# A change to a kernel

A Trainium2 kernel in Tile. Each change is traced through the code before it is run; then its result is given, and at the end why.

## The inputs

From the reference program:

~~~python
D_MODEL = 1024
BATCH = 1
SEQ = 256
DEPTH = 2
A_HEADS = 16
A_KV_HEADS = 4
A_HEAD_DIM = 64
A_REP = A_HEADS // A_KV_HEADS
IDX_HEADS = 8
IDX_DIM = 64
IDX_TOPK_MAX = 256
Q_BLOCK = 128
A_Q = A_HEADS * A_HEAD_DIM
A_KV = A_KV_HEADS * A_HEAD_DIM
A_IN = A_Q + 2 * A_KV + IDX_HEADS * IDX_DIM + IDX_DIM + IDX_HEADS
A_SPLITS = (A_Q, A_Q + A_KV, A_Q + 2 * A_KV, A_Q + 2 * A_KV + IDX_HEADS * IDX_DIM,
            A_Q + 2 * A_KV + IDX_HEADS * IDX_DIM + IDX_DIM)
B_HEADS = 4
B_DK = D_MODEL // 2 // B_HEADS
B_DV = D_MODEL // B_HEADS
B_GATE_RANK = 16
B_GATE_TAU = 16.0
B_CHUNK = 64
B_QK = B_HEADS * B_DK
B_V = B_HEADS * B_DV
B_IN = 2 * B_QK + 2 * B_V + B_GATE_RANK
B_SPLITS = (B_QK, 2 * B_QK, 2 * B_QK + B_V, 2 * B_QK + 2 * B_V)
D_FF = 4 * D_MODEL
ROPE_THETA = 500000.0
ROT_DIM = A_HEAD_DIM // 4
LN_EPS = 1e-5
RMS_EPS = 1e-6
DN_ALPHA = (2 * DEPTH) ** 0.25
DN_BETA = (8 * DEPTH) ** -0.25
N_A_LAYERS = (DEPTH + 1) // 2
N_B_LAYERS = DEPTH // 2
DEPTH_2 = 1
def setup_inputs(seed=0):
    out = dict(first_inputs(seed))
    for name, value in second_inputs(seed + 1).items():
        if name != "x":
            out[name + "_2"] = value
    return out
def setup_inputs(seed=0):
    import zlib
    import numpy as np
    out = dict(_drawn_inputs(seed))
    spreads = {}
    factors = {'b_b_a': 4.426,
     'b_g_norm': 8.0,
     'b_fgt_2': 32.856,
     'lam_q1_2': 4.431,
     'lam_k1_2': 3.186,
     'lam_k2_2': 2.822,
     'diff_norm_2': 2.768,
     'b_glu_2': 7.302,
     'conv_dw_b_2': 3.971,
     'conv_ln_g_2': 2.797,
     'conv_ln_b_2': 8.0,
     'b_gate_2': 8.0,
     'ffn_dw_b_2': 3.892}
    for name, (base, spread) in spreads.items():
        noise = np.random.default_rng([zlib.crc32(name.encode()), seed]).standard_normal(out[name].shape)
        drawn = base * np.exp(spread * noise) if base else spread * noise
        out[name] = __import__('jax').numpy.asarray(drawn.astype(out[name].dtype))
    for name, factor in factors.items():
        out[name] = (out[name] * factor).astype(out[name].dtype)
    return out
~~~

## The kernel

This version passes the check below. Parts that the changes do not touch are left out, as marked.

~~~python
import math
from contextlib import ExitStack
import numpy as np
import concourse.bass as bass
import concourse.tile as tile
from concourse import mybir
F32 = mybir.dt.float32
F32R = mybir.dt.float32r
BF16 = mybir.dt.bfloat16
I32 = mybir.dt.int32
U32 = mybir.dt.uint32
AF = mybir.ActivationFunctionType
ALU = mybir.AluOpType
AX = mybir.AxisListType
PSUM = bass.MemoryType.PSUM
P = 128
NT = 2
NEG = -1.0e30
GONE = -3.0e38
ALPHA = 4 ** 0.25
SLOTS, SPARE, ROWS_AFTER = 8, 2, 12
MEMORY_AT = 2
ALONE = (2, 2)
LAST = (2, 3)
PHASES = (5.0, 5.2, 5.2, 5.4, 5.4, 5.4, 5.4, 5.4)
# ... lines 26 to 32 stand in the diff
ENOUGH, SPLIT_PRIO, LAZY_PRIO = 2, 15, 1200
N_SMALL = 4 * 31 + 4 + 8 + 12 + 32 + 44 * 3 + 44
# ... lines 35 to 41 stand in the diff
def shape_constants():
    j = np.arange(P)[:, None]
    i = np.arange(P)[None, :]
    c = np.zeros((P, C_N), np.float32)
    c[:, C_ID:C_ID + P] = (i == j)
    c[:, C_MC + P:C_MC + 2 * P] = np.where(i <= j, 0.0, NEG)
    a = np.zeros((P, A_N), np.float32)
    a[:, A_IF:A_IF + 8] = (np.float32(500000.0) ** (-np.arange(0, 16, 2, dtype=np.float32) / np.float32(16)))[None]
    b = np.zeros((P, B_N), np.float32)
    same = (i // 64) == (j // 64)
    b[:, B_CH:B_CH + P] = ((j <= i) & same) / 16.0
    b[:, B_SF:B_SF + P] = ((j > i) & same) / 16.0
    for n, s in enumerate(LEVELS):
        if s:
            m = ((i // (2 * s)) == (j // (2 * s))) & ((i // s) % 2 == 1) & ((j // s) % 2 == 0)
        else:
            m = i == j
        b[:, B_LV + n * P:B_LV + (n + 1) * P] = m
    d = np.zeros((P, D_N), np.float32)
# ... lines 61 to 66 stand in the diff
        self.ready = None
class Take:
    def __init__(self, res, n=1):
        self.res, self.n = res, n
class Slots:
    def __init__(self, n):
        self.free = [0.0] * n
class Task(Event):
    def __init__(self, gen, prio, t, name):
        super().__init__()
        self.gen, self.prio, self.t, self.name = gen, prio, t, name
        self.own, self.engine, self.pending = t, None, None
    def since(self, engine):
        return self.own if engine == self.engine else self.t
    def wait(self, t):
        self.own, self.t = max(self.own, t), max(self.t, t)
TABLES = {AF.Exp: 0, AF.Tanh: 0, AF.Ln: 1, AF.Sin: 2}
class Flow:
    OWN = 0.08
    BIAS, BULK = 0.001, 20
    LATENCY = dict(pe=0.3, act=0.25, dve=0.3, pool=0.06, sp=0.0)
    def __init__(self):
        self.clock = dict(pe=0.0, dve=0.0, act=0.0, pool=0.0, sp=0.0, dma=0.0)
        self.tasks, self.cur, self.table = [], None, 0
    def spawn(self, gen, prio=None, name=""):
        c = self.cur
        task = Task(gen, c.prio if prio is None else prio, c.t if c else 0.0, name)
        self.tasks.append(task)
        self.step(task)
        return task
    def step(self, task):
        outer, self.cur = self.cur, task
        try:
            task.pending = next(task.gen)
        except StopIteration:
            task.ready = task.t
            self.tasks.remove(task)
        self.cur = outer
    def op(self, engine, cost, latency=None):
        task = self.cur
        end = max(self.clock[engine], task.since(engine)) + cost
        self.clock[engine] = end
        task.own = end + (self.OWN if engine in ("dve", "act") else 0.0)
        task.engine = engine
        task.t = max(task.t, end + (self.LATENCY[engine] if latency is None else latency))
    def signal(self, event):
        event.ready = self.cur.t
    def put(self, slots):
        slots.free.append(self.cur.t)
    def run(self):
        while self.tasks:
            moved = True
            while moved:
                moved = False
                for task in sorted(self.tasks, key=lambda x: x.prio):
                    p = task.pending
                    if isinstance(p, Take) and len(p.res.free) >= p.n:
                        p.res.free.sort()
                        task.wait(p.res.free[p.n - 1])
                        del p.res.free[:p.n]
                    elif isinstance(p, Event) and p.ready is not None:
                        task.wait(p.ready)
                    else:
                        continue
                    self.step(task)
                    moved = True
                    break
            best = None
            for n, task in enumerate(self.tasks):
                e = task.pending
                if isinstance(e, str):
                    prio = task.prio
                    if e == "bulk":
                        e, prio = "pe", prio + self.BULK
                    key = (max(task.since(e), self.clock[e]) + self.BIAS * prio, prio, n)
                    if best is None or key < best[0]:
                        best = key, task
            if best is None:
                if not self.tasks:
                    return
# ... lines 147 to 200 left out
class Build:
# ... lines 202 to 214 left out
    def bank(self, shape):
        yield Take(self.banks)
        return self.ps.tile(list(shape), F32, tag="w", name=self.nm("w"))
# ... lines 218 to 263 left out
    def high_parts(self):
        for u in self.order:
            yield u
            for p in u.parts:
# ... lines 268 to 273 left out
                self.act.copy(p.hi, raw)
                self.flow.signal(p.hi_done)
    def low_parts(self):
        for u in self.order:
            for p in u.parts:
                yield p.hi_done
                yield "dve"
                self.dve.tensor_tensor(p.lo, u.raw[p.sl], p.hi.bitcast(F32), op=ALU.subtract)
# ... lines 282 to 344 left out
    def split(self, hi, lo, src, scale=None):
        yield "act"
        if scale is None:
            self.act.copy(hi, src)
            yield "dve"
            self.dve.tensor_tensor(lo, src, hi.bitcast(F32), op=ALU.subtract)
        else:
            self.act.activation(hi, src, AF.Copy, scale=scale)
            yield "dve"
            self.dve.scalar_tensor_tensor(lo, src, scale, hi.bitcast(F32), op0=ALU.mult, op1=ALU.subtract)
    def transposes(self, src, cols):
        pt = yield from self.bank([P, len(cols), P])
        yield "pe"
        for n, c in enumerate(cols):
            self.pe.transpose(pt[:, n, :], src[:, c:c + P], self.ident)
        return pt
    def half_to_fm(self, src, i, dst, tk):
        pt = yield from self.bank([P, 4, P])
        n = 4 // PIECES
        subs = []
        for c in range(0, 4, n):
            yield "pe"
            for x in range(c, c + n):
                self.pe.transpose(pt[:, x, :], src[:, i * 512 + x * P:i * 512 + (x + 1) * P], self.ident)
# ... lines 369 to 373 left out
    def to_fm(self, src, hi, lo, sl, n, scale=None):
        for c in range(0, n, 4):
            m = min(4, n - c)
            pt = yield from self.transposes(src, [(c + i) * P for i in range(m)])
            yield from self.split(hi[:, c:c + m, sl], lo[:, c:c + m, sl], pt, scale)
            self.drop()
    def rstd(self, out, ss, scale, eps):
        n = _free(ss)
        yield "dve"
        self.dve.tensor_scalar(ss, ss, scale, eps, op0=ALU.mult, op1=ALU.add)
        yield "pool"
        self.pool.tensor_tensor(out, ss, self.mhalf[:, 0:1].to_broadcast([P, n]) if n > 1 else self.mhalf[:, 0:1],
# ... lines 386 to 388 left out
    def small(self, tag, n, bufs=1):
        return self.tiny.tile([P, n], F32, tag=tag, name=self.nm(tag), bufs=bufs)
# ... lines 391 to 425 left out
    def ln_residual(self, t, h, accs, first_done, kg, kb, split=True):
        st = self.tiny.tile([P, 2, 6], F32, tag=f"lnst{t}", name=self.nm("lnst"), bufs=1)
        mv = self.small(f"lnmv{t}", 2)
        r = self.small(f"lnr{t}", 1)
# ... lines 430 to 433 left out
        def late():
# ... lines 435 to 441 left out
            def half(i):
                sl = slice(i * 512, i * 512 + 512)
                yield "dve"
                self.dve.scalar_tensor_tensor(h[:, sl], h[:, sl], mv[:, 0:1], g[:, sl], op0=ALU.subtract, op1=ALU.mult)
# ... lines 446 to 473 left out
    def mlp(self, t, i, accs, first_done):
# ... lines 475 to 493 left out
        for f in range(9):
# ... lines 495 to 498 left out
            if f > 0:
# ... lines 500 to 512 left out
                if m.used[g] == NT:
# ... lines 514 to 543 left out
    def rope_tables(self):
# ... lines 545 to 556 left out
        for t in range(NT):
# ... lines 558 to 561 left out
        self.dve.tensor_scalar(n, n, 12582912.0, 12582912.0, op0=ALU.add, op1=ALU.subtract)
        rest = 2 * math.pi
        for i in range(4):
            if i < 3:
                e = 2.0 ** (math.floor(math.log2(rest)) - 7)
                cc = math.floor(rest / e) * e
            else:
                cc = float(np.float32(rest))
            rest -= cc
            self.dve.scalar_tensor_tensor(w, n, -cc, w, op0=ALU.mult, op1=ALU.add)
# ... lines 572 to 578 left out
        for t in range(NT):
# ... lines 580 to 585 left out
    def rotate(self, out, src, t, scaled, heads):
        yield self.rope_done
        tab = self.rope[t][1 if scaled else 0]
        c = tab[:, 0:1, :].to_broadcast([P, heads, 8])
        s = tab[:, 1:2, :].to_broadcast([P, heads, 8])
# ... lines 591 to 598 left out
        tt(out[:, :, 0:8], w[0], w[1], op=ALU.subtract)
        tt(out[:, :, 8:16], w[2], w[3], op=ALU.add)
    def masked_exp(self, logits, nk, bias, ss):
# ... lines 602 to 604 left out
        lg = yield from self.bank([P, 2, 256])
        yield "pe"
        logits(lg)
        yield "dve"
        for i in range(2):
            self.dve.tensor_tensor_reduce(p[:, i, :nk], lg[:, i, :nk], bias[i], 1.0, GONE, ALU.add, ALU.max, mx[:, i:i + 1])
# ... lines 611 to 613 left out
        for i in range(2):
            self.act.activation(p[:, i, :nk], p[:, i, :nk], AF.Exp, bias=nm[:, i:i + 1], accum_out=ss[i])
        return p
    def soft_chain(self, logits, nk, bias, ss, pv):
        p = yield from self.masked_exp(logits, nk, bias, ss)
        yield from self.prob_pv(p, nk, pv)
        self.give(self.prk)
    def prob_pv(self, p, nk, pv):
        k = nk // P
        pt = yield from self.bank([P, 2, k, P])
        yield "pe"
        for i in range(2):
            for c in range(k):
                self.pe.transpose(pt[:, i, c, :], p[:, i, c * P:(c + 1) * P], self.ident)
        pT = yield from self.take(self.pTk)
        yield "act"
        self.act.copy(pT[:, :, :k, :], pt)
# ... lines 631 to 634 left out
    def normalize(self, o, ov, ss, heads, d):
        yield "dve"
        self.dve.reciprocal(ss, ss)
        self.dve.tensor_tensor(o.rearrange("p (h d) -> p h d", d=d), ov,
                               ss.rearrange("p (h o) -> p h o", o=1).to_broadcast([P, heads, d]), op=ALU.mult)
        self.drop()
    def causal(self, t):
        nk = P * (t + 1)
        return self.C[:, C_MC + 2 * P - nk:C_MC + 2 * P], nk
# ... lines 644 to 652 left out
    def layer_a(self, t, h, xT, first_done):
        pA = self.pA
        nk = P * (t + 1)
# ... lines 656 to 660 left out
        sc = pA.tile([P, 256], F32, name=f"score{t}")[:, :nk]
        bias = pA.tile([P, 256], F32, name=f"bias{t}")[:, :nk]
        cb, _ = self.causal(t)
        def index_part(pp, c0, heads):
# ... lines 665 to 667 left out
            self.act.activation(dst[:, :, 16:], src[:, :, 16:], AF.Copy, scale=0.125)
            yield from self.rotate(dst, src, t, True, heads)
            if heads == 3:
                src = pp[:, 192:256].rearrange("p (h d) -> p h d", d=64)
                yield "act"
                self.act.copy(ik[:, 0:1, 16:], src[:, :, 16:])
# ... lines 674 to 677 left out
        def select(parts):
# ... lines 679 to 683 left out
            self.act.copy(iqT, pt)
# ... lines 685 to 687 left out
            self.act.copy(self.ikT[:, t * P:(t + 1) * P], pt[:, 0, :])
# ... lines 689 to 692 left out
            for a in range(2):
                for i in range(2):
                    rl = yield from self.take(self.prk)
                    r = rl[:, 0:512].rearrange("p (a b) -> p a b", b=256)[:, :, :nk]
                    lg = yield from self.bank([P, 2, 256])
                    yield "pe"
                    for m in range(2):
                        self.pe.matmul(lg[:, m, :nk], iqT[i * 64:i * 64 + 64, 2 * a + m, :],
                                       self.ikT[i * 64:i * 64 + 64, :nk], start=True, stop=True)
                    yield "act"
                    self.act.activation(r, lg[:, :, :nk], AF.Relu)
                    self.drop()
                    yield "dve"
                    for m in range(2):
                        hd = 4 * a + 2 * m + i
                        self.dve.scalar_tensor_tensor(sc, r[:, m, :], iw[:, hd:hd + 1], cb if hd == 0 else sc,
                                                      op0=ALU.mult, op1=ALU.add)
                    self.give(self.prk)
            m8 = self.small(f"m8{t}", 8)
# ... lines 712 to 724 left out
        sel = self.spawn(select(parts))
# ... lines 726 to 728 left out
        def kv_part(pp):
# ... lines 730 to 732 left out
            self.act.copy(kd[:, :, 0, 16:], src[:, :, 16:])
            self.act.copy(v, pp[:, 256:512])
# ... lines 735 to 740 left out
            self.act.copy(self.kT[:, :, t * P:(t + 1) * P], pt)
# ... lines 742 to 745 left out
        def q_part(pp, half):
# ... lines 747 to 750 left out
            self.act.activation(dst[:, :, 16:], src[:, :, 16:], AF.Copy, scale=0.125)
# ... lines 752 to 756 left out
            self.act.copy(qT[:, 4 * half:4 * half + 4, :], pt)
# ... lines 758 to 764 left out
        def attend(half):
            yield qs[half]
            yield sel
# ... lines 768 to 770 left out
            ss = self.small(f"ss{t}{half}", 8)
            chains = []
            for g in (2 * half, 2 * half + 1):
                for i in range(2):
                    slot = [4 * (g % 2) + 2 * m + i for m in range(2)]
                    def logits(lg, g=g, i=i):
                        for m in range(2):
                            self.pe.matmul(lg[:, m, :nk], qT[i * 64:i * 64 + 64, 2 * g + m, :],
                                           self.kT[i * 64:i * 64 + 64, g, :nk], start=True, stop=True)
# ... lines 780 to 784 left out
                    chains.append(self.spawn(self.soft_chain(logits, nk, [bias] * 2, [ss[:, n:n + 1] for n in slot], pv)))
# ... lines 786 to 804 left out
    def log_sigmoid(self, e, z):
        yield "act"
        self.act.activation(e, z, AF.Abs)
        self.act.activation(e, e, AF.Exp, scale=-1.0)
        self.act.activation(e, e, AF.Ln, bias=1.0)
        yield "dve"
        self.dve.scalar_tensor_tensor(e, z, 0.0, e, op0=ALU.min, op1=ALU.subtract)
# ... lines 812 to 832 left out
    def layer_b(self, t, xT, first_done):
# ... lines 834 to 838 left out
        def r_part(pps, i0):
            i = i0
            for pp in pps:
# ... lines 842 to 844 left out
                self.act.activation(G[:, sl], pp[:, 0:n], AF.Tanh, scale=0.5)
# ... lines 846 to 853 left out
            self.dve.tensor_tensor(g3, g3, self.gn.rearrange("p (o b) -> p o b", o=1).to_broadcast([P, 2, 256]), op=ALU.mult)
        def gates(pz, r):
# ... lines 856 to 859 left out
            self.act.copy(al[:, 0:16], pz)
# ... lines 861 to 867 left out
            self.pe.transpose(pt[0:17, :], al, self.ident)
            alT = pB.tile([17, P], F32, name=f"alT{t}")
            yield "act"
            self.act.copy(alT, pt[0:17, :])
# ... lines 872 to 888 left out
            self.act.copy(bT, pb)
# ... lines 890 to 908 left out
        def qk_part(pp, which):
# ... lines 910 to 914 left out
            self.act.activation(tm, pp, AF.Copy, scale=128 ** -0.5 if which == 0 else 1.0)
# ... lines 916 to 918 left out
            self.act.copy(fm["qk"[which]], pt)
# ... lines 920 to 932 left out
        def levels(par):
            qT, kT, at = fm["q"], fm["k"], fm["a"]
            lq, lk, d = self.lv[par]
            for n, s in list(enumerate(LEVELS))[par::2]:
                yield Take(self.lvk[par])
                if s:
                    ref = half(bT, s, 0)[:, :, s - 1:s].to_broadcast([P, 256 // s, s])
                    yield "dve"
                    self.dve.tensor_tensor(half(d, s, 1), half(bT, s, 1), ref, op=ALU.subtract)
                    self.dve.tensor_tensor(half(d, s, 0), ref, half(bT, s, 0), op=ALU.subtract)
# ... lines 943 to 946 left out
                    self.dve.tensor_tensor(half(lk, s, 0), half(kT, s, 0), half(d, s, 0), op=ALU.mult)
                    a, b = lq, lk
                else:
                    a, b = qT, kT
# ... lines 951 to 957 left out
                self.dve.copy_predicated(at, m.bitcast(U32).to_broadcast([P, 4, P]), pa)
# ... lines 959 to 973 left out
        def v_part(pp, which):
            yield "act"
            self.act.copy(v[:, which * 512:which * 512 + 512], pp)
# ... lines 977 to 979 left out
        def state_steps():
            for x in vs + [qk[1], gt]:
                yield x
            for c in range(2):
# ... lines 984 to 990 left out
                for hp in range(2):
# ... lines 992 to 997 left out
                    if S[c] is None:
                        yield "act"
                        self.act.copy(new[:, 2 * hp:2 * hp + 2, :], pu)
# ... lines 1001 to 1022 left out
        ssq, r4 = self.small(f"ssq{t}", 4), self.small(f"r4{t}", 4)
# ... lines 1024 to 1076 left out
    def warm(self):
        z = self.tiny.tile([P, P], BF16, name="zeros")
# ... lines 1079 to 1146 left out
    def pre_norm(self, tag, x, key, dst, evs=None, z=None):
# ... lines 1148 to 1151 left out
        ss, r = self.small(f"pns{tag}", 2), self.small(f"pnr{tag}", 1)
        def first(i):
# ... lines 1154 to 1157 left out
            self.act.activation(z[:, sl], x[:, sl], AF.Square, scale=1 / 32, accum_out=ss[:, i:i + 1])
# ... lines 1159 to 1173 left out
    def post_norm(self, t, x, accs, key, first_done, parts=2):
        ss, r = self.small(f"qns{t}", 2), self.small(f"qnr{t}", 1)
# ... lines 1176 to 1178 left out
            box["z"] = yield from self.take(self.b4, [P, 1024])
            box["g"] = yield from self.row(key)
        def first(i):
            sl = slice(i * 512, i * 512 + 512)
            yield begun
            if i == 0:
                yield first_done
            z, g = box["z"], box["g"]
            yield "act"
            self.act.activation(z[:, sl], accs[i], AF.Square, scale=1 / 32, accum_out=ss[:, i:i + 1])
            yield "dve"
            self.dve.tensor_tensor(z[:, sl], accs[i], g[:, sl], op=ALU.mult)
            self.drop()
        begun = self.spawn(start())
        early = self.spawn(first(0))
        def last(i):
            n = 1024 // parts
            sl = slice(i * n, i * n + n)
            yield "dve"
            self.dve.scalar_tensor_tensor(x[:, sl], box["z"][:, sl], r, x[:, sl], op0=ALU.mult, op1=ALU.add)
        def end(subs):
            for s in subs:
                yield s
            self.row_used(key)
            self.give(self.b4)
        def late():
            yield from first(1)
            yield early
            yield from self.rms(r, ss, 1e-6)
            subs = [self.spawn(last(i)) for i in range(parts)]
            self.spawn(end(subs))
            return subs
        return late()
    def open_right(self):
        a = self.a
        pm = self.pm = self.sub(self.es2, "pm", right=True)
        self.b4 = self.kind(pm, "b4", 11, [P, 4, 256])
        self.spawn(self.setup_second(), 5, "setup2")
    def open_left(self):
        pn = self.pn = self.sub(self.es2, "pn")
        self.tmk = self.kind(pn, "tm", 3, [P, 512])
        self.gtk = self.kind(pn, "gt", 3, [P, 4, 256])
        self.prk = self.kind(pn, "pr", 5, [P, 528])
        self.pTk = self.kind(pn, "pT", 2, [P, 2, 2, P])
        self.bk = self.kind(pn, "bias", 3, [P, 256])
        self.flow.signal(self.left_open)
    def setup_second(self):
        a, pm = self.a, self.pm
        sm = pm.tile([P, N_SMALL], F32, name="small")
        self.CD = pm.tile([P, D_N], F32, name="CD")
        self.bf, self.dn = pm.tile([P, 8], F32, name="bf"), pm.tile([P, P], F32, name="dn")
        lam = pm.tile([P, 256], F32, name="lam")
        for dst, k in ((sm, "small"), (self.CD, "const_d")):
            yield "pool"
            self.pool.dma_start(dst, a[k])
        for dst, k in ((self.bf, "b_fgt"), (self.dn, "diff_norm"), (lam, "lam")):
            yield "sp"
            self.spread(dst, a[k])
        self.flow.cur.wait(self.flow.cur.t + MARGIN)
        o, v = 0, {}
        for k, n in (("cw", 124), ("cb", 4), ("bglu", 8), ("sw", 12), ("bgate", 32), ("fw", 132), ("fb", 44)):
            v[k] = sm[:, o:o + n]
            o += n
        self.v2 = v
        yield "dve"
        for k in (v["cw"], v["bgate"], v["bglu"][:, 4:8]):
            self.dve.tensor_scalar(k, k, 0.5, None, op0=ALU.mult)
        lambda_init = 0.8 - 0.6 * math.exp(-0.3 * 0)
        self.dve.tensor_scalar(self.dn, self.dn, 1.0 - lambda_init, None, op0=ALU.mult)
        lam = lam.rearrange("p (a b) -> p a b", b=64)
        ls, self.nlam = self.small("ls", 2), self.small("nlam", 1)
        for i in range(2):
            self.dve.tensor_tensor(lam[:, 2 * i, :], lam[:, 2 * i, :], lam[:, 2 * i + 1, :], op=ALU.mult)
        self.dve.tensor_reduce(ls, lam[:, 0:4:2, :], axis=AX.X, op=ALU.add)
        yield "act"
        self.act.activation(ls, ls, AF.Exp)
        yield "dve"
        self.dve.scalar_tensor_tensor(self.nlam, ls[:, 1:2], lambda_init, ls[:, 0:1], op0=ALU.subtract, op1=ALU.subtract)
        self.gl = pm.tile([P, 4, 286], F32, tag="gl", name="gl", bufs=1)
        self.xs = pm.tile([P, 4, 258], F32, tag="xs", name="xs", bufs=1)
# ... lines 1259 to 1265 stand in the diff
        s1 = self.column_unit
        def s2(w, n0, n=512, k_tot=8):
            return self.unit_list([(w, k0, n0, n) for k0 in range(0, k_tot, 4)], 2)
        r = s2("w_in", 1024) + s2("w_in", 2560, 260) + s2("w_in", 2820, 260)
        r += [s1("w_in", n0) for n0 in MIX_COLS]
        for n in BRANCHES:
            for hb in range(2):
                r += [s1("w_gate", n * 1024 + hb * 512 + q * 256) for q in range(2)]
                r += self.unit_list([(f"w_branch{n}", 0, hb * 512, 512)], 1, 2)
        r += self.unit_list(self.wide_units("w_out", 8), 2)
        r += s2("w_xkv", 0) + s2("w_xq", 0) + s2("w_xkv", 512)
        r += self.unit_list(self.wide_units("w_xo", 4), 2)
        for f in range(12):
            if f < FFN_ALONE:
                for k0 in (0, 4):
                    rows = a["w_up"][k0 * P:(k0 + 4) * P, :].rearrange("(c p) n -> p c n", p=P)
                    r.append((("w_up", k0, f * 256), tuple(rows[:, :, n0 + f * 256:n0 + f * 256 + 256] for n0 in (0, 2816)), 2, 1))
            elif f < 11:
                r += [s1("w_up", f * 256), s1("w_up", 2816 + f * 256)]
            if f > 0:
                r.append((("w_down", f - 1), a["w_down"][(f - 1) * 256:f * 256, :].rearrange("(c p) n -> p c n", p=P), 2, 1))
        return r
    def second(self, t, x, outs):
        tk = self.tok(t)
        hT = self.xt
        dst = [y[:, :, tk] for y in hT]
        yield from self.pre_norm(t, x, "norm_mix_pre", dst, outs)
        self.flow.signal(self.hT_done[t])
        if t == 0:
            self.av, self.fv = (yield from self.take(self.b4, [P, 2, 512])), (yield from self.take(self.b4, [P, 2, 512]))
        def value(pp, dst, n, done):
            yield "act"
            self.act.copy(dst, pp[:, 0:n])
            if n == _free(pp):
                self.drop()
            else:
                self.spawn(self.forget_gates(t, pp[:, n:n + 8]), name=f"fg{t}")
            if done:
                self.flow.signal(done)
        for n0, n, to, done in ((1024, 512, self.av[:, t, :], self.v_done[0][t]), (2560, 260, self.fv[:, t, 0:260], None),
                                (2820, 252, self.fv[:, t, 260:512], self.v_done[1][t])):
            pp = yield from self.bank([P, 260 if n < 512 else 512])
            yield from self.s2(pp, hT, tk, "w_in", n0)
            self.spawn(value(pp, to, n, done))
        self.phase(5, t)
        yield self.mixed_done[0]
        m = self.mixT
        fd = Event()
        accs = []
        for _ in range(2):
            accs.append((yield from self.bank([P, 512])))
        pn = self.post_norm(t, x, accs, "norm_mix_post", fd)
        yield from self.s2_wide(accs, lambda k: (m[0][k // 4][:, k % 4, tk], m[1][k // 4][:, k % 4, tk]), tk, "w_out", 8,
                                self.mixed_done, first_done=fd)
        self.seen["w_out"] = self.seen.get("w_out", 0) + 1
        if self.seen["w_out"] == 2:
            self.give(*[self.b4] * 4)
        evs = yield from pn
        yield from self.pre_norm(t, x, "norm_x_pre", dst, evs)
        self.phase(6, t)
        accs, fd, wide = yield from self.cross(t)
        pn = self.post_norm(t, x, accs, "norm_x_post", fd)
        yield from wide
        evs = yield from pn
        yield from self.pre_norm(t, x, "norm_ffn_pre", dst, evs)
        self.flow.signal(self.hf_done[t])
    def s1_unit(self, w, n0, sink):
        pp = yield from self.bank([P, 2, 256])
        for i in range(2):
            p = yield from self.half(i, w, 0, n0, high=True)
            yield from self.columns_by_half(pp[:, i, :], p, self.xt, slice(0, P), 8)
            self.used(p)
        return self.spawn(sink(pp))
    def columns(self):
        yield self.left_open
        for t in range(NT):
            yield self.hT_done[t]
        v, gl, xs = self.v2, self.gl, self.xs
        a = self.a
        def copy(dst, b, scale=None, done=None):
            def sink(pp):
                yield "act"
                if scale is None:
                    self.act.copy(dst[:, 2 * b:2 * b + 2, :], pp)
                else:
                    self.act.activation(dst[:, 2 * b:2 * b + 2, :], pp, AF.Copy, scale=scale)
                self.drop()
                if done:
                    self.flow.signal(done)
            return sink
        def heads(n0, fn):
# ... lines 1357 to 1359 left out
            for b in range(2):
                for i, (dst, m0, scale) in enumerate(((q, n0, 0.125), (k, n0 + 512, None))):
                    yield from self.s1_unit("w_in", m0 + b * 256, copy(dst, b, scale, evs[b][i]))
                if b == 0:
                    tasks = [self.spawn(fn(t, q, k, evs), 5 + t, f"{fn.__name__}{t}") for t in range(NT)]
# ... lines 1365 to 1378 left out
        def glu_g(ca, b, first):
            def sink(pp):
                th = yield from self.take(self.tmk, [P, 2, 256])
                yield "act"
                for i in range(2):
                    c = 2 * b + i
                    self.act.activation(th[:, i, :], pp[:, i, :], AF.Tanh, bias=v["bglu"][:, 4 + c:5 + c], scale=0.5)
# ... lines 1386 to 1409 left out
        for b in range(2):
            sc = yield from self.take(self.tmk, [P, 2, 256])
            e = yield from self.s1_unit("w_in", 5128 + b * 256, copy(sc, 0))
# ... lines 1413 to 1416 left out
        for b in range(2):
            es.append((yield from self.s1_unit("w_in", 4616 + b * 256, copy(sb, b))))
        self.spawn(self.short_branch(acc, sb, shorts, es), 12, "short")
        for n in BRANCHES:
            for hb in range(2):
                gt = yield from self.take(self.gtk)
                evs = []
                for q in range(2):
                    c0 = n * 8 + hb * 4 + q * 2
                    def sink(pp, c0=c0, q=q, gt=gt):
                        yield "act"
                        for i in range(2):
                            self.act.activation(gt[:, 2 * q + i, :], pp[:, i, :], AF.Tanh, scale=0.5,
# ... lines 1430 to 1451 left out
    def conv_branch(self, acc, convs):
# ... lines 1453 to 1456 left out
        sub = [self.spawn(self.conv_norm(t, acc, br, cl)) for t in range(NT)]
# ... lines 1458 to 1462 left out
    def conv_norm(self, t, acc, br, cl):
        pt = yield from self.bank([P, 512])
        yield "pe"
        for c in range(4):
            self.pe.transpose(pt[:, c * P:(c + 1) * P], acc[:, c, self.tok(t)], self.ident)
        st, mv, r = self.small(f"cst{t}", 6), self.small(f"cmv{t}", 2), self.small(f"cr{t}", 1)
# ... lines 1469 to 1474 left out
        self.dve.scalar_tensor_tensor(z, pt, mv[:, 0:1], cl[:, 0:512], op0=ALU.subtract, op1=ALU.mult)
# ... lines 1476 to 1479 left out
        self.act.activation(th, z, AF.Tanh, scale=0.5)
# ... lines 1481 to 1497 left out
        e = self.br[n]
        if e.begun is None:
            e.begun = Event()
            e.parts = yield from self.hilo4()
            self.flow.signal(e.begun)
        else:
            yield e.begun
        return e.parts
    def br_tile_done(self, n):
        e = self.br[n]
        e.tiles += 1
        if e.tiles == NT:
            self.flow.signal(e)
    def diff_attention(self, t, qT, kT, evs):
        nk = P * (t + 1)
        mask = self.CD[:, D_MD + 2 * P - nk:D_MD + 2 * P]
        v = self.av
        for x in self.v_done[0][:t + 1]:
            yield x
        ov = yield from self.bank([P, 4, P])
        def chain(a):
            for x in evs[a]:
                yield x
            ss = self.small(f"dss{t}{a}", 4)
            pr = []
            for i in range(2):
                def logits(lg, i=i):
                    for m in range(2):
                        self.pe.matmul(lg[:, m, :nk], qT[i * 64:i * 64 + 64, 2 * a + m, self.tok(t)],
                                       kT[i * 64:i * 64 + 64, 2 * a + m, :nk], start=True, stop=True)
                pr.append((yield from self.masked_exp(logits, nk, [mask] * 2, [ss[:, 2 * i + m:2 * i + m + 1] for m in range(2)])))
            yield "dve"
            self.dve.reciprocal(ss, ss)
            self.dve.tensor_scalar(ss[:, 2:4], ss[:, 2:4], self.nlam, None, op0=ALU.mult)
            for m in range(2):
                p0, p1 = pr[0][:, m, :nk], pr[1][:, m, :nk]
                self.dve.tensor_scalar(p0, p0, ss[:, m:m + 1], None, op0=ALU.mult)
                self.dve.scalar_tensor_tensor(p0, p1, ss[:, 2 + m:3 + m], p0, op0=ALU.mult, op1=ALU.add)
            self.give(self.prk)
            def pv(pT):
                for m in range(2):
                    h = 2 * a + m
                    for k in range(t + 1):
                        self.pe.matmul(ov[:, h, :], pT[:, m, k, :], v[:, k, h * P:(h + 1) * P],
                                       start=(k == 0), stop=(k == t))
            yield from self.prob_pv(pr[0], nk, pv)
            self.give(self.prk)
        sub = [self.spawn(chain(0))]
        yield sub[0]
        sub.append(self.spawn(chain(1)))
        yield sub[1]
        br = yield from self.br_parts(0, t)
        ss, r = self.small(f"dqs{t}", 4), self.small(f"dqr{t}", 4)
        y = yield from self.take(self.tmk)
        yield "act"
        for h in range(4):
            self.act.activation(y[:, h * P:(h + 1) * P], ov[:, h, :], AF.Square, accum_out=ss[:, h:h + 1])
        yield from self.rstd(r, ss, 1.0 / P, 1e-6)
        yield "dve"
        for h in range(4):
            self.dve.scalar_tensor_tensor(y[:, h * P:(h + 1) * P], ov[:, h, :], r[:, h:h + 1], self.dn,
                                          op0=ALU.mult, op1=ALU.mult)
        self.drop()
        yield from self.to_fm(y, br[0], br[1], self.tok(t), 4)
        self.give(self.tmk)
        self.br_tile_done(0)
    def forget_gates(self, t, pz):
        yield self.ready_2
        if t == 0:
            self.fz = self.small("fz", 8 * NT)
        yield "dve"
        self.dve.tensor_tensor(self.fz[:, 8 * t:8 * t + 8], pz, self.bf, op=ALU.add)
        self.drop()
        self.flow.signal(self.fz_done[t])
        if t == 0:
            return
        yield self.fz_done[0]
        lf = self.small("lf", 8 * NT)
        yield from self.log_sigmoid(lf, self.fz)
        pc = yield from self.bank([P, 512])
# ... lines 1578 to 1594 stand in the diff
        nk = P * (t + 1)
        mask, _ = self.causal(t)
        v = self.fv
        for x in self.v_done[1][:t + 1] + [self.fg_done]:
            yield x
        ov = yield from self.bank([P, 8, 64])
        ss = self.small(f"fss{t}", 8)
        def chain(a, i):
            for x in evs[a]:
                yield x
            hd = [4 * a + 2 * m + i for m in range(2)]
            bs = []
            for m in range(2):
                b = yield from self.take(self.bk)
                yield "dve"
                self.dve.tensor_scalar(b[:, :nk], mask, self.cq[t][:, hd[m]:hd[m] + 1], None, op0=ALU.add)
# ... lines 1611 to 1620 stand in the diff
                        self.pe.matmul(ov[:, hd[m], :], pT[:, m, k, :], v[:, k, hd[m] * 64:hd[m] * 64 + 64],
                                       start=(k == 0), stop=(k == t))
            p = yield from self.masked_exp(logits, nk, bs, [ss[:, n:n + 1] for n in hd])
            self.give(self.bk, self.bk)
            yield from self.prob_pv(p, nk, pv)
            self.give(self.prk)
        for a in range(2):
            for i in range(2):
                yield self.spawn(chain(a, i))
        br = yield from self.br_parts(1, t)
        y = yield from self.take(self.tmk)
        yield from self.normalize(y, ov, ss, 8, 64)
        yield from self.to_fm(y, br[0], br[1], self.tok(t), 4)
        self.give(self.tmk)
        self.br_tile_done(1)
    def branches(self):
        yield self.left_open
        mixed = []
        for pos, n in enumerate(BRANCHES):
            if pos == MEMORY_AT:
                self.spawn(self.memory(), 9, "memory")
            for hb in range(2):
                g = self.gates[n, hb]
                yield g
                yield self.br[n]
                if pos == 0:
                    mixed.append((yield from self.take(self.b4)))
                if pos == 3:
                    if hb == 0:
                        self.mixT = [[None, None], [None, None]]
                    for i in range(2):
                        self.mixT[i][hb] = yield from self.take(self.b4, dtype=F32R)
                subs = []
                for q in range(2):
                    pb = yield from self.bank([P, 2, 256])
                    p = yield from self.half(q, f"w_branch{n}", 0, hb * 512, high=True)
                    for i in range(2):
                        yield from self.columns_by_half(pb[:, i, :], p, self.br[n].parts, self.tok(i), 4)
                    self.used(p)
                    subs.append(self.spawn(self.combine(pb, g, q, hb, pos, mixed[hb])))
                self.spawn(self.combined(subs, hb, pos))
            self.give(self.b4, self.b4)
    def combine(self, pb, g, q, hb, pos, mixed):
        yield g.evs[q]
        c = slice(2 * q, 2 * q + 2)
        g2 = g.gt[:, c, :]
        yield "dve"
        if pos == 0:
            self.dve.scalar_tensor_tensor(mixed[:, c, :], g2, 1.0, pb, op0=ALU.add, op1=ALU.mult)
            self.drop()
        else:
            self.dve.scalar_tensor_tensor(g2, g2, 1.0, pb, op0=ALU.add, op1=ALU.mult)
            self.drop()
            self.dve.tensor_tensor(mixed[:, c, :], mixed[:, c, :], g2, op=ALU.add)
        if pos == 3:
            yield from self.split(self.mixT[0][hb][:, c, :], self.mixT[1][hb][:, c, :], mixed[:, c, :], 0.5)
    def combined(self, subs, hb, pos):
        for x in subs:
            yield x
        self.give(self.gtk)
        if pos == 3:
            self.give(self.b4)
            self.flow.signal(self.mixed_done[hb])
    def memory(self):
        mTs = []
        for t in range(NT):
            if t:
                yield self.br[2]
                yield self.br[3]
                mT = [self.pm.tile([P, 8, P], F32R, tag=x, name=self.nm("mT"), bufs=1) for x in ("gl", "xs")]
            else:
                yield Take(self.b4, 2)
                mT = [self.buffer(self.b4, [P, 8, P], F32R) for _ in range(2)]
            yield Take(self.b4, 2)
            m = self.buffer(self.b4, [P, 1024])
            yield "sp"
            self.sp.dma_start(m, self.a["mem"][self.tok(t), :])
            self.flow.cur.wait(self.flow.cur.t + 4)
            yield from self.pre_norm(f"m{t}", m, "norm_mem", mT, z=self.buffer(self.b4, [P, 1024]))
            self.give(self.b4, self.b4)
# ... lines 1701 to 1705 left out
        def keys(t, pp):
            k = yield from self.take(self.tmk)
            yield "act"
            self.act.copy(k, pp)
# ... lines 1710 to 1713 left out
            self.act.copy(xk[:, :, self.tok(t)], pt)
            self.drop()
            self.flow.signal(self.xk_done[t])
        def values(t, pp):
            yield "act"
            self.act.copy(xv[:, t, :], pp)
# ... lines 1720 to 1726 left out
        subs = [self.spawn(run(t), 9 + t, f"mem{t}") for t in range(NT)]
# ... lines 1728 to 1730 left out
    def cross(self, t):
        tk = self.tok(t)
        scale = P ** -0.5
# ... lines 1734 to 1737 left out
        self.act.copy(q, pp)
        self.drop()
        pt = yield from self.transposes(q, [c * P for c in range(4)])
# ... lines 1741 to 1743 left out
        self.act.copy(qT, pt)
# ... lines 1745 to 1749 left out
        ss = self.small(f"xss{t}", 4)
        def chain(b):
# ... lines 1752 to 1754 left out
            lg = yield from self.bank([P, 2, 256])
            yield "pe"
            for m in range(2):
                self.pe.matmul(lg[:, m, :], qT[:, 2 * b + m, :], xk[:, 2 * b + m, :], start=True, stop=True)
            yield "dve"
            self.dve.tensor_reduce(mx, lg, axis=AX.X, op=ALU.max)
            self.dve.tensor_scalar(nm, mx, -scale, None, op0=ALU.mult)
            yield "act"
            for m in range(2):
                self.act.activation(p[:, m, :], lg[:, m, :], AF.Exp, bias=nm[:, m:m + 1], scale=scale,
# ... lines 1765 to 1799 left out
    def ffn_columns(self, t, f, pu):
# ... lines 1801 to 1803 left out
        self.act.copy(u, pu)
# ... lines 1805 to 1812 left out
        for c in range(4):
            self.pe.transpose(e.pp[c // 2][:, c % 2, self.tok(t)], u[:, c * P:(c + 1) * P], self.ident)
        self.give(self.tmk)
        self.flow.signal(e.tiles[t])
    def ffn(self):
        self.alone = []
        for f in range(FFN_ALONE):
            e = Event()
            e.tiles = [Event() for _ in range(NT)]
            self.alone.append(e)
        for t in range(NT):
            self.spawn(self.ffn_alone(t))
        for t in range(NT):
# ... lines 1826 to 1829 left out
        def conv(u, part, f):
            def sink(pp):
                for i in range(2):
                    c = part * 22 + 2 * f + i
                    yield "act"
                    self.act.activation(u[:, i, :], pp[:, i, :], AF.Identity, scale=fw[:, c, 2:3], bias=fb[:, c:c + 1])
# ... lines 1836 to 1844 left out
        def gated(us, evs, cur):
# ... lines 1846 to 1849 left out
            self.act.activation(th, ug, AF.Tanh, scale=0.5)
# ... lines 1851 to 1862 left out
        ends = [self.spawn(self.finish(t, accs[2 * t:2 * t + 2], fds[t])) for t in range(NT)]
# ... lines 1864 to 1895 left out
    def finish(self, t, accs, fd):
        x = self.h[t]
        self.flow.cur.prio = END[t]
        parts = OUT_PARTS[t]
# ... lines 1900 to 1916 left out
    def run(self):
# ... lines 1918 to 1923 left out
        with ExitStack() as es:
# ... lines 1925 to 1930 left out
            self.tiny = pool("tiny")
# ... lines 1932 to 1937 left out
            self.ident = self.C[:, C_ID:C_ID + P]
# ... lines 1939 to 1951 left out
            for _ in range(2):
                m = Event()
                m.begun, m.leads, m.here, m.uT, m.used = False, Event(), [Event() for _ in range(NT)], [None] * 8, [0] * 8
                m.taken, m.ready = [Event() for _ in range(8)], [Event() for _ in range(8)]
                self.mlps.append(m)
            self.uk = [self.kind(self.mid, f"u{t}", 1, [P, 512]) for t in range(NT)]
# ... lines 1958 to 1995 left out
            def setup():
                yield "sp"
                self.sp.dma_start(self.C, a["const_c"])
                self.tokens = [self.hold.tile([P, 1024], F32, name=f"h{t}") for t in range(NT)]
                self.flow.cur.t = 0.0
                self.first_tokens = [[Event(), Event()] for t in range(NT)]
# ... lines 2002 to 2006 left out
                self.kT = self.pA.tile([P, 4, 256], F32, name="kT")
# ... lines 2008 to 2023 left out
def lay_out(inputs):
# ... lines 2025 to 2043 left out
    small = [
# ... lines 2045 to 2051 left out
    d["small"] = np.concatenate(small, 1)
    assert d["small"].shape[1] == N_SMALL
# ... lines 2054 to 2070 left out
~~~

## The check

Each version is built for the chip and then run in the instruction-level simulator with its race detector on. The run must end, and the outputs must be finite and agree with the reference within bounds. A version can fail by a data race, a semaphore race, a deadlock, NaN or inf, wrong values, a read of memory that it has not written, or a refusal by the build. The simulator fills memory that was never written with NaN and refuses most reads of bytes that still belong to an earlier tile. Tile gives a tile its slot at its first write; tiles of one tag take their slots in the order in which the code first writes them, while other ready work may be reordered; a deadlock over slots is found when the kernel is built.

## Change 1, to the kernel above

~~~diff
--- before.py
+++ after.py
@@ -26,7 +26,7 @@
 TILE = 0.1
 FFN_ALONE = 1
 WARM = 60
-OUT_PARTS = (2, 4)
+OUT_PARTS = (2, 2)
 PIECES = 1
 END = (300, 5)
 MARGIN = 6.0
@@ -35,7 +35,7 @@
 C_ID, C_MC, C_N = 0, 128, 384
 A_IF, A_N = 0, 8
 B_CH, B_SF, B_LV, B_N = 0, 128, 256, 256 + 7 * 128
-D_UI, D_US, D_MD, D_N = 0, 128, 256, 512
+D_UI, D_US, D_MD, D_SEL, D_N = 0, 128, 256, 512, 520
 BRANCHES = (0, 1, 3, 2)
 MIX_COLS = (0, 512, 256, 768, 3080, 3592, 3336, 3848, 1536, 2048, 1792, 2304, 5128, 4104, 5384, 4360, 4616, 4872)
 LEVELS = (32, 16, 8, 4, 2, 1, 0)
@@ -61,6 +61,7 @@
     d[:, D_UI:D_UI + P] = (j <= i)
     d[:, D_US:D_US + P] = 1.0
     d[:, D_MD + P:D_MD + 2 * P] = np.where(i // 64 <= j // 64, 0.0, NEG)
+    d[:, D_SEL:D_SEL + 8] = (j == i[:, :8]) | (j == i[:, :8] + 32)
     return {"const_c": c, "const_a": a, "const_b": b, "const_d": d}
 class Event:
     def __init__(self):
@@ -1259,7 +1260,7 @@
         yield "pool"
         self.pool.memset(self.gl[:, :, 0:30], 0.0)
         self.pool.memset(self.xs[:, :, 0:2], 0.0)
-        self.fR = pm.tile([8, 256], F32, name="fR")
+        self.fR, self.sel = pm.tile([40, 256], F32R, name="fR"), pm.tile([40, 8], F32R, name="sel")
         self.flow.signal(self.ready_2)
     def second_units(self):
         a = self.a
@@ -1578,17 +1579,27 @@
         yield "pe"
         self.pe.matmul(pc[:, 0:8 * NT], self.CD[:, D_UI:D_UI + P], lf, start=True, stop=False)
         self.pe.matmul(pc[:, 8:16], self.CD[:, D_US:D_US + P], lf[:, 0:8], start=False, stop=True)
-        c = self.small("cc", 8 * NT)
+        c, nc = self.small("cc", 8 * NT), self.tiny.tile([P, 8 * NT], F32R, name="ncc")
+        w = self.tiny.tile([P, NT, 40], F32, name="wcc")
+        yield "pool"
+        self.pool.memset(w, 0.0)
         yield "dve"
         self.dve.tensor_copy(c, pc[:, 0:8 * NT])
         self.drop()
         self.cq = [c[:, 8 * i:8 * i + 8] for i in range(NT)]
-        pt = yield from self.bank([P, 2, P])
+        yield "act"
+        self.act.activation(nc, c, AF.Copy, scale=-1.0)
+        self.act.copy(self.sel, self.CD[0:40, D_SEL:D_SEL + 8])
+        yield "dve"
+        c3, n3 = (x.rearrange("p (a b) -> p a b", b=8) for x in (c, nc.bitcast(F32)))
+        self.dve.tensor_copy(w[:, :, 0:8], n3)
+        self.dve.scalar_tensor_tensor(w[:, :, 32:40], c3, -1.0, n3, op0=ALU.mult, op1=ALU.subtract)
+        pt = yield from self.bank([P, NT, P])
         yield "pe"
         for i in range(NT):
-            self.pe.transpose(pt[0:8, i, :], self.cq[i], self.ident)
+            self.pe.transpose(pt[0:40, i, :], w[:, i, :], self.ident)
         yield "act"
-        self.act.activation(self.fR, pt[0:8, :, :].rearrange("p a b -> p (a b)"), AF.Copy, scale=-1.0)
+        self.act.copy(self.fR, pt[0:40, :, :].rearrange("p a b -> p (a b)"))
         self.drop()
         self.flow.signal(self.fg_done)
     def forget_attention(self, t, qT, kT, evs):
@@ -1611,10 +1622,9 @@
                 bs.append(b[:, :nk])
             def logits(lg):
                 for m in range(2):
+                    self.pe.matmul(lg[:, m, :], self.sel[:, hd[m]:hd[m] + 1].to_broadcast([40, P]), self.fR, start=True, stop=False)
                     self.pe.matmul(lg[:, m, :nk], qT[i * 64:i * 64 + 64, 2 * a + m, self.tok(t)],
-                                   kT[i * 64:i * 64 + 64, 2 * a + m, :nk], start=True, stop=False)
-                    self.pe.matmul(lg[:, m, :nk], self.ident[0:8, hd[m]:hd[m] + 1].to_broadcast([8, P]),
-                                   self.fR[:, :nk], start=False, stop=True)
+                                   kT[i * 64:i * 64 + 64, 2 * a + m, :nk], start=False, stop=True)
             def pv(pT):
                 for m in range(2):
                     for k in range(t + 1):
~~~

### Trace

1. The hunks in order.
- `OUT_PARTS` goes from (2, 4) to (2, 2); `finish` reads it as `parts`.
- `D_SEL` = 512 is new, and `D_N` goes from 512 to 520; this sizes `const_d` and the tile `CD`.
- `d[:, 512:520]` is filled with a selector.
- `fR` goes from [8, 256] F32 to [40, 256] F32R; `sel` is a new [40, 8] F32R tile in `pm`.
- `forget_gates` gains the tiles `nc` [P, 16] F32R and `w` [P, 2, 40] F32, a GpSimd memset, two ScalarE writes, two VectorE writes, transposes to `pt[0:40]` and a copy into `fR`. PSUM banks of tag `w` are used as before.
- `logits` in `forget_attention` issues the bias matmul first, over `lg[:, m, :]`, with `start=True`; q·k follows with `start=False`.

2. `OUT_PARTS`. Tile 1 now has 2 parts of 1024 // 2 = 512 columns, and `last(i)` covers 0:512 and 512:1024. The rest of `finish` (lines 1900 to 1916) is left out. In the printed lines nothing is fixed at 4.

3. The selector. `j` is [128, 1] and `i[:, :8]` is [1, 8], so the right side is [128, 8]. Column h holds 1 at rows h and h + 32. Within rows 0:40, h = 0 gives rows 0 and 32, and h = 7 gives rows 7 and 39. `D_MD` ends at 256 + 256 = 512, so the regions do not overlap. `d` and `CD` are both sized by `D_N`, and `dma_start(dst, a[k])` fills all 520 columns.

4. Writers before readers.
- `nc`: written whole by `activation(nc, c, AF.Copy, scale=-1.0)`, after `tensor_copy(c, pc[:, 0:16])`.
- `w`: `memset(w, 0.0)` writes all 80 columns. VectorE then overwrites 0:8 and 32:40 for each of the 2 tiles. Columns 8:32 stay zero, so no NaN reaches the transpose.
- `sel`: written by `act.copy(self.sel, self.CD[0:40, 512:520])`.
- `pt[0:40, i, :]`: written for i = 0, 1; `fR` copies exactly 40 × 256.
- This part of `forget_gates` runs once, since `if t == 0: return`, so `name="ncc"` and `name="wcc"` are created once. `forget_attention` yields on `self.fg_done` before any matmul is traced, and that signal follows the copy into `fR`.

5. Does the local `nc` or the tag clash? The method addresses engines through `self.act`, `self.dve`, `self.pe` and `self.pool`, so the local name hides nothing it uses. `w` lives in `self.tiny`, while the tag "w" of `bank` belongs to `self.ps`. `sel` in `layer_a` is a task, not a tile. No slot is shared by the printed lines.

6. Values. Let hi = `nc` = −c rounded to F32R. Then `w[..., 0:8]` = hi, and `scalar_tensor_tensor(c3, -1.0, n3, mult, subtract)` gives −c − hi = lo. This is the arithmetic of `split` with scale −1. `c3[:, i, :]` is `c[:, 8i:8i+8]`, the same as `cq[i]`. After the transpose, `fR[h, 128 i + k]` = hi and `fR[32 + h, 128 i + k]` = lo for key token 128 i + k. The copy into F32R leaves hi unchanged and rounds only the small lo. The product with selector column h sums rows h and 32 + h, which is −c to second order, the bias that the old matmul added. Rows 8:32 give 0 × 0.

7. The written-bits of PSUM. `lg` is [P, 2, 256] F32: 2048 bytes, one bank. The Trainium skill, "PSUM — Partial Sum Buffer", states that a first matmul clears the bits of the whole bank on the quadrants written, and that matmuls start and complete in program order. It warns that when a second group starts in one bank × quadrant while a first is open there, the first group's next matmul without the start flag overwrites its partial sum. Is a group open when the bits are cleared? Run for t = 0 (nk = 128):
- m = 0, bias, start: clears the bank, writes and sets columns 0:256.
- m = 0, q·k, no start: columns 0:128 are set, so it adds. Group 0 is complete.
- m = 1, bias, start: clears the bits, keeps the data in 0:256, writes and sets 256:512.
- m = 1, q·k: adds on 256:384.
For t = 1 (nk = 256) the adds cover 0:256 and 256:512. The four chains (a, i) give hd = [0, 2], [1, 3], [4, 6], [5, 7], all within 0:8. The clearing always follows the last matmul of group 0. For t = 0, columns 128:256 receive no `stop=True` matmul; the same page gives the last flag no observable effect, and `masked_exp` reads only `lg[:, i, :nk]`.

8. Row tiles. The Trainium skill, "TensorE: Matmul & The Clock Gate", ties the row position to the start partition of the operands, and the PSUM page warns that different row tiles must not write one bank × quadrant at once. For i = 0, bias uses partitions 0:40 and q·k 0:64; both start at row 0. For i = 1, bias uses 0:40 and q·k uses 64:128: disjoint row groups, adjacent on TensorE, writing one bank. The sequence is bias(0), qk(64), bias(0), qk(64). Before the change it was qk(64), bias(0:8), qk(64), bias(0:8), so the alternation existed already. That does not close the question. The measured collision concerns row tiles of one tiling mode, and K = 40 beside K = 64 may now round to one tile height, where K = 8 beside K = 64 may not have. How K = 40 rounds, and whether F32R forces the full array, the Trainium skill does not say. The wrapper behind `self.pe` is left out (lines 147 to 200). The suspicion stays open as possible, not certain.

9. Legality.
- All PSUM writes are 4-byte: F32 transposes of `w[:, i, :]` [128, 40] to `pt[0:40, i, :]`, starting at partition 0.
- The bias matmul has both operands F32R, K = 40 from partition 0, 256 output columns, within one bank.
- Both F32R operands are produced by ScalarE into F32R tiles, as `split` produces `hi`; no casting DMA is involved.
- `scalar_tensor_tensor` has both SBUF inputs starting at partition 0, so the quadrant rule holds.
- GpSimd touches only the SBUF tile `w`.
- A stationary F32R operand with a zero column step, and an F32R matmul grouped with an F32 one, are new; on both the Trainium skill does not say.

10. Neighbours and banks. The memset of `w` and the VectorE writes to it are a write-after-write on one tile, which Tile orders by semaphore, as it does `c` → `nc` → `w` → `pt` → `fR`. Banks: `pc` is taken and dropped, `pt` is taken and dropped, two and two as before. No wait was removed. The new `yield "pool"` holds `pc` a little longer, with no slot needed to proceed.

11. Space. `fR` keeps 1024 bytes per partition. `CD` grows by 32, `sel` adds 32, `nc` 64 and `w` 320: 448 bytes. The total cannot be formed from the printed lines.

12. Weighing. No fault is certain. The possible ones, in the order met: a build refusal of the broadcast F32R operand (step 9), then a bank conflict between row tiles for i = 1 (step 8). Values, first writes and written-bits all close. The riskiest new access is `matmul(lg[:, m, :], ..., start=True)` at m = 1, which clears the bank's bits; it is closed by the q·k matmul with `start=False, stop=True` standing inside the same trip of `for m in range(2)`. The forecast is a pass.

Verdict before the run: it passes the check (chance of passing: 66 in 100).

### Result

The version failed with a data race.

~~~text
PsumBankConflict: PSUM bank conflict (core 0): PE WRITE(w_1119_7005) and the earlier PE WRITE(w_1119_7005) both use PSUM bank 4, partitions 0-31, and nothing orders them: the earlier instruction is PE instruction #4241 and engine PE is only synchronized with PE instructions through #4196. PSUM collision: two Tensor Engine matmuls from different row tiles (stationary operands at SBUF partitions 0 and 64, tiling mode 64x128) write the same PSUM bank quadrant (partitions 0-127 and 0-127) without ordering. The PE array runs different row tiles of one tiling mode concurrently; on trn2 this is NRT error 1004 (PSUM_COLLISION) at 4 or more fp32 columns per matmul and silently wrong sums at 1-2 columns.
Prior Instruction I-7009 :  PE Matmult out=[dt.float32@w_1119_7005_set:[[512, 128], [1, 256]]] in=[dt.float32r@fR_4341_set:[[256, 40], [1, 256]], dt.float32r@sel_4342_set+1:[[8, 40], [0, 128]]] start_tensor_calc=True stop_tensor_calc=False tile_size=(64, 128) tile_position=(0, 0) 
Current Instruction I-7010 :  PE Matmult out=[dt.float32@w_1119_7005_set:[[512, 128], [1, 128]]] in=[dt.float32@b4_1069_6665_set+65536:[[1024, 64], [1, 128]], dt.float32@b4_1068_6664_set+65536:[[1024, 64], [1, 128]]] start_tensor_calc=False stop_tensor_calc=True tile_size=(64, 128) tile_position=(64, 0) 
~~~

## Trying a fix

Step 8 left this possible. K = 40 rounded to `tile_size=(64, 128)` at row 0; q·k for i = 1 has that size at row 64, so I-7009 and I-7010 collide. Rows 0:16 suffice for hi and lo, likely restoring the smaller tile of K = 8.

~~~diff
--- before.py
+++ after.py
@@ -62,5 +62,5 @@
     d[:, D_US:D_US + P] = 1.0
     d[:, D_MD + P:D_MD + 2 * P] = np.where(i // 64 <= j // 64, 0.0, NEG)
-    d[:, D_SEL:D_SEL + 8] = (j == i[:, :8]) | (j == i[:, :8] + 32)
+    d[:, D_SEL:D_SEL + 8] = (j == i[:, :8]) | (j == i[:, :8] + 8)
     return {"const_c": c, "const_a": a, "const_b": b, "const_d": d}
 class Event:
@@ -1261,5 +1261,5 @@
         self.pool.memset(self.gl[:, :, 0:30], 0.0)
         self.pool.memset(self.xs[:, :, 0:2], 0.0)
-        self.fR, self.sel = pm.tile([40, 256], F32R, name="fR"), pm.tile([40, 8], F32R, name="sel")
+        self.fR, self.sel = pm.tile([16, 256], F32R, name="fR"), pm.tile([16, 8], F32R, name="sel")
         self.flow.signal(self.ready_2)
     def second_units(self):
@@ -1581,5 +1581,5 @@
         self.pe.matmul(pc[:, 8:16], self.CD[:, D_US:D_US + P], lf[:, 0:8], start=False, stop=True)
         c, nc = self.small("cc", 8 * NT), self.tiny.tile([P, 8 * NT], F32R, name="ncc")
-        w = self.tiny.tile([P, NT, 40], F32, name="wcc")
+        w = self.tiny.tile([P, NT, 16], F32, name="wcc")
         yield "pool"
         self.pool.memset(w, 0.0)
@@ -1590,15 +1590,15 @@
         yield "act"
         self.act.activation(nc, c, AF.Copy, scale=-1.0)
-        self.act.copy(self.sel, self.CD[0:40, D_SEL:D_SEL + 8])
+        self.act.copy(self.sel, self.CD[0:16, D_SEL:D_SEL + 8])
         yield "dve"
         c3, n3 = (x.rearrange("p (a b) -> p a b", b=8) for x in (c, nc.bitcast(F32)))
         self.dve.tensor_copy(w[:, :, 0:8], n3)
-        self.dve.scalar_tensor_tensor(w[:, :, 32:40], c3, -1.0, n3, op0=ALU.mult, op1=ALU.subtract)
+        self.dve.scalar_tensor_tensor(w[:, :, 8:16], c3, -1.0, n3, op0=ALU.mult, op1=ALU.subtract)
         pt = yield from self.bank([P, NT, P])
         yield "pe"
         for i in range(NT):
-            self.pe.transpose(pt[0:40, i, :], w[:, i, :], self.ident)
+            self.pe.transpose(pt[0:16, i, :], w[:, i, :], self.ident)
         yield "act"
-        self.act.copy(self.fR, pt[0:40, :, :].rearrange("p a b -> p (a b)"))
+        self.act.copy(self.fR, pt[0:16, :, :].rearrange("p a b -> p (a b)"))
         self.drop()
         self.flow.signal(self.fg_done)
@@ -1623,5 +1623,5 @@
             def logits(lg):
                 for m in range(2):
-                    self.pe.matmul(lg[:, m, :], self.sel[:, hd[m]:hd[m] + 1].to_broadcast([40, P]), self.fR, start=True, stop=False)
+                    self.pe.matmul(lg[:, m, :], self.sel[:, hd[m]:hd[m] + 1].to_broadcast([16, P]), self.fR, start=True, stop=False)
                     self.pe.matmul(lg[:, m, :nk], qT[i * 64:i * 64 + 64, 2 * a + m, self.tok(t)],
                                    kT[i * 64:i * 64 + 64, 2 * a + m, :nk], start=False, stop=True)
~~~

With K = 16 the bias matmul should take a 32-row tile, as K = 8 likely did in the version that passed with the same alternation against row 64. Selector column h now sums rows h and h + 8, still hi plus lo. Both halves of `w` are written, and `w` needs 192 bytes less. The remaining risks are F32R at the smaller tile and a later numerical fault. Chance of passing: 85 in 100.

The patched version passed the check.

The run confirms that 16 rows with the unchanged matmul order close the conflict, and the check found no other fault behind it; the patched version was not run on a chip. The tile size it took is not printed, and the wrapper behind `self.pe` is left out, so the try's "likely" stands as inference. The patch cures the fault without added order and keeps the hi and lo rows. The memset of `w` is now redundant, since both halves are overwritten.

## Why change 1 failed

The deciding rule is in "PSUM — Partial Sum Buffer": two TensorE writes from different row tiles of one tiling mode into one bank × quadrant collide, and queue order does not separate them. Before the change the bias matmul had 8 rows, which likely put it in a 32-row mode, apart from that of q·k. A chip would be harmed: at 128 and 256 columns that page gives error 1004.

The trace in hindsight. Step 8 reached the pair: "disjoint row groups, adjacent on TensorE, writing one bank". It then stopped at "How K = 40 rounds" and ranked the fault "possible, not certain". The skill pages do give the tile heights: the array works in 32-row strips and tiles to 32 or 64. So 40 rows exceed 32 and fit 64, the height of the q·k operands, while the old `to_broadcast([8, P])` fits 32. The doubt whether F32R forces the full array is settled by the message: its F32R matmul has a 64-row tile.

The two matmuls stand back to back after one `yield "pe"`, so for i = 1 nothing in the code but queue order separates them. Step 12 was wrong to say "No fault is certain": it named the matmul that clears the written-bits as the riskiest access and forecast a pass. The possible refusal of step 9 did not occur; the patched version keeps the broadcast F32R operand and passes. The counts of steps 3, 7 and 11 hold for change 1.

To carry over. When a change alters the row count, the start partition or the order of matmuls that write one PSUM bank, round their row counts to the tile height (32, 64 or 128) and compare their start partitions. Two matmuls of one tiling mode at different row positions, writing the same quadrants of one bank with only queue order between them, are a bank collision.
